# A change to a kernel

A Trainium2 kernel in Tile. Each change is traced through the code before it is run; then its result is given, and at the end why.

## The inputs

From the reference program:

~~~python
D_MODEL = 1024
BATCH = 1
SEQ = 512
DEPTH = 2
N_A_LAYERS = DEPTH // 2
N_B_LAYERS = DEPTH - N_A_LAYERS
GDN_HEADS = 8
GDN_DK = 128
GDN_DV = 128
GDN_QK_WIDTH = GDN_HEADS * GDN_DK
GDN_V_WIDTH = GDN_HEADS * GDN_DV
GDN_CONV = 4
GDN_CHUNK = 64
GDN_IN_WIDTH = 2 * GDN_QK_WIDTH + 2 * GDN_V_WIDTH + 2 * GDN_HEADS
FOX_HEADS = 16
FOX_HD = 64
FOX_WIDTH = FOX_HEADS * FOX_HD
FOX_QBLOCK = 128
KV_WIDTH = 2 * FOX_WIDTH + FOX_HEADS
D_FF = int(math.ceil(8 * D_MODEL / 3 / 256) * 256)
RMS_EPS = 1e-6
kernel_name = "yoco_gdn_fox_hybrid"
_drawn_inputs = setup_inputs
def setup_inputs(seed: int = 0) -> dict:
    key = jax.random.key(seed)
    ks = jax.random.split(key, 20)
    f32 = jnp.float32
    def w(k, shape, fan_in):
        return jax.random.normal(k, shape, f32) * (fan_in ** -0.5)
    def gain(k, shape):
        return 1.0 + 0.1 * jax.random.normal(k, shape, f32)
    x = jax.random.normal(ks[0], (BATCH, SEQ, D_MODEL), f32)
    a_init = jax.random.uniform(ks[9], (N_A_LAYERS, GDN_HEADS), f32, 1.0, 16.0)
    dt = jnp.exp(jax.random.uniform(ks[10], (N_A_LAYERS, GDN_HEADS), f32, math.log(1e-3), math.log(0.1)))
    return {
        "x": x,
        "pre_mix_norm": gain(ks[1], (DEPTH, D_MODEL)),
        "post_mix_norm": gain(ks[2], (DEPTH, D_MODEL)),
        "pre_ffn_norm": gain(ks[3], (DEPTH, D_MODEL)),
        "post_ffn_norm": gain(ks[4], (DEPTH, D_MODEL)),
        "w_ffn_in": w(ks[5], (DEPTH, D_MODEL, 2 * D_FF), D_MODEL),
        "w_ffn_out": w(ks[6], (DEPTH, D_FF, D_MODEL), D_FF),
        "gdn_w_in": w(ks[7], (N_A_LAYERS, D_MODEL, GDN_IN_WIDTH), D_MODEL),
        "gdn_conv": w(ks[8], (N_A_LAYERS, GDN_CONV, 2 * GDN_QK_WIDTH + GDN_V_WIDTH), GDN_CONV),
        "gdn_a_log": jnp.log(a_init),
        "gdn_dt_bias": dt + jnp.log(-jnp.expm1(-dt)),
        "gdn_out_norm": gain(ks[11], (N_A_LAYERS, GDN_DV)),
        "gdn_w_out": w(ks[12], (N_A_LAYERS, GDN_V_WIDTH, D_MODEL), GDN_V_WIDTH),
        "kv_norm": gain(ks[13], (D_MODEL,)),
        "w_kv": w(ks[14], (D_MODEL, KV_WIDTH), D_MODEL),
        "b_forget": 2.0 + 0.5 * jax.random.normal(ks[15], (FOX_HEADS,), f32),
        "fox_w_q": w(ks[16], (N_B_LAYERS, D_MODEL, FOX_WIDTH), D_MODEL),
        "fox_w_o": w(ks[17], (N_B_LAYERS, FOX_WIDTH, D_MODEL), FOX_WIDTH),
    }
def setup_inputs(seed=0):
    import zlib
    import numpy as np
    out = dict(_drawn_inputs(seed))
    spreads = {}
    factors = {}
    for name, (base, spread) in spreads.items():
        noise = np.random.default_rng([zlib.crc32(name.encode()), seed]).standard_normal(out[name].shape)
        drawn = base * np.exp(spread * noise) if base else spread * noise
        out[name] = __import__('jax').numpy.asarray(drawn.astype(out[name].dtype))
    for name, factor in factors.items():
        out[name] = (out[name] * factor).astype(out[name].dtype)
    return out
~~~

## The kernel

This version passes the check below. Parts that the changes do not touch are left out, as marked.

~~~python
from contextlib import ExitStack
import numpy as np
import concourse.bass as bass
import concourse.tile as tile
from concourse import mybir
from concourse._compat import with_exitstack
from concourse.tensor_handle import DRamTensorHandle, PSumTensorHandle, SBTensorHandle
F32 = mybir.dt.float32
F32R = mybir.dt.float32r
BF16 = mybir.dt.bfloat16
AF = mybir.ActivationFunctionType
ALU = mybir.AluOpType
AX = mybir.AxisListType
P = 128
T = 512
D = 1024
KT = D // P
NC = T // P
GH = 8
FH = 16
DFF = 2816
FT = DFF // P
EPS = 1e-6
NEG = -1e30
ORDERED = {mybir.EngineType.PE, mybir.EngineType.DVE, mybir.EngineType.Activation, mybir.EngineType.Pool,
           mybir.EngineType.SP}
SLACK = 0.1
NEVER = 1e9
class Tile:
    def __init__(self, tag, index, pool, shape, dt, name, kw):
        self.tag, self.index, self.name, self.tile = tag, index, name, None
        self.before, self.last, self.cells, self.uses, self.first = None, None, {}, [], None
        space = str(pool.space)
        handle = PSumTensorHandle if bass.MemoryType.PSUM in space else DRamTensorHandle if bass.MemoryType.DRAM in space else SBTensorHandle
        self.proto = handle(name, shape, dt).ap()
        self.make = lambda: pool.tile(shape, dt, name=name, **kw)
    def real(self):
        if self.tile is None:
            self.tile = self.make()
        return self.tile
class View:
    def __init__(self, tensor, steps, proto):
        self.tensor, self.steps, self.proto = tensor, steps, proto
    def __getattr__(self, name):
        if name in ("rearrange", "bitcast", "unsqueeze", "broadcast_to"):
            return lambda *a, **k: View(self.tensor, (*self.steps, (name, a, k)), getattr(self.proto, name)(*a, **k))
        return getattr(self.proto, name)
    def __getitem__(self, key):
        return View(self.tensor, (*self.steps, ("__getitem__", (key,), {})), self.proto[key])
    def real(self):
        v = self.tensor.real()
        for name, a, k in self.steps:
            v = getattr(v, name)(*a, **k)
        return v
    def cells(self):
        (row, n), *dims = self.proto.ap
        key = (self.proto.offset, self.proto.ap, self.proto.dtype)
        if key not in CELLS:
            b = 2 if self.proto.dtype == BF16 else 4
            at = np.zeros(1, int) + self.proto.offset % row
            for step, count in dims:
                at = (at[:, None] + step * np.arange(count)[None]).reshape(-1)
            cols = np.unique(at * b // 128)
            p0 = self.proto.offset // row
            CELLS[key] = [(q, int(c)) for q in range(p0 // 32, (p0 + n - 1) // 32 + 1) for c in cols]
        return CELLS[key]
CELLS = {}
class Item:
    def __init__(self, eng, call, op, args, kw, plan):
        self.eng, self.call, self.op, self.args, self.kw = eng, call, op, args, kw
        self.on = "SP" if op == "dma_start" else eng
        self.busy, self.late, self.shares, self.outs, self.ins, self.grid = plan.noted
        self.step = plan.step
    def issue(self):
        real = lambda v: v.real() if isinstance(v, View) else v
        self.call(*[real(v) for v in self.args], **{k: real(v) for k, v in self.kw.items()})
class Group:
    def __init__(self, index, item):
        self.index, self.on, self.items, self.busy = index, item.on, [item], item.busy
        self.late, self.shares, self.grid = item.late, item.shares, item.grid
        self.before, self.after = {}, {}
def change(old, new):
    if None in (old, new) or old == new:
        return 0.0
    return 0.09 if new[0] and not old[0] else 0.05 if old[1:] != new[1:] else 0.0
class Plan:
    def __init__(self):
        self.free = dict.fromkeys(("PE", "DVE", "ACT", "POOL", "SP"), 0.0)
        self.written, self.read = {}, {}
        self.base, self.tags, self.bufs, self.held = {}, {}, {}, set()
        self.shared, self.finish, self.grid = [], 0.0, None
        self.items, self.step = [], 0
    def now(self):
        return self.free["PE"]
    def idle_until(self, t):
        self.free["PE"] = max(self.free["PE"], t)
    def engine(self, eng, name):
        plan = self
        class Planned:
            def __getattr__(self, op):
                def emit(*args, **kw):
                    plan.note(name, op, args, kw)
                    plan.items.append(Item(name, getattr(eng, op), op, args, kw, plan))
                return emit
        return Planned()
    def tile(self, tag, bufs, pool, shape, dt, name):
        names = self.tags.setdefault(tag or name, [])
        self.bufs[tag or name] = bufs
        assert len(names) < bufs or names[-bufs].name not in self.held, (tag, names[-bufs].name)
        at = 0.0
# ... lines 111 to 121 left out
    def parts(ap):
        row, *dims = ap.ap
        lo = ap.offset % row[0] if row[0] else ap.offset
        hi = lo + sum(max(0, step) * (n - 1) for step, n in dims)
        return range(lo // P, hi // P + 1)
    def hold(self, t, on=True):
        (self.held.add if on else self.held.discard)(t.tensor.name)
    def drop(self, t):
        self.read[t.tensor.name] = {0: 0.0}
    def slot(self, tag):
        names = self.tags.get(tag, [])
        bufs = self.bufs.get(tag, 0)
        if len(names) < bufs or not bufs:
            return 0.0
        old = names[-bufs].name
        if not self.read.get(old) or old in self.held:
            return NEVER
        return max(v for d in (self.written, self.read) for v in d.get(old, {}).values())
    def ready(self, *aps):
        t = 0.0
        for ap in aps:
            name = ap.tensor.name
            d = self.written.get(name, {})
            t = max([t, self.base.get(name, 0.0)] + [d.get(i, 0.0) for i in self.parts(ap)])
        return t
# ... lines 147 to 150 left out
        psum = any(bass.MemoryType.PSUM in str(a.space) for a in ins)
# ... lines 152 to 244 left out
        same = g and it.on == "PE" == g.on and it.step == g.items[-1].step and it.grid == g.grid
# ... lines 246 to 252 left out
        def after(other, lat):
            if other is not g:
                follow[other] = max(follow.get(other, -1.0), lat)
# ... lines 256 to 314 left out
        at, e = best
# ... lines 316 to 355 left out
ROUNDS = 4
STAY = 0.0
LOG = []
# ... lines 359 to 379 left out
):
    nc = tc.nc
    plan = Plan()
    PE, DVE, ACT, POOL, SP = (
# ... lines 384 to 386 left out
    def pool(name, bufs=1, **kw):
        return ctx.enter_context(tc.tile_pool(name=name, bufs=bufs, **kw))
# ... lines 389 to 393 left out
    kpool = pool("work")
    spool = pool("small")
    psum = pool("psum", space=bass.MemoryType.PSUM)
    dram = pool("dram", space=bass.MemoryType.DRAM)
    counter = [0]
    def nm(s):
        counter[0] += 1
        return f"{s}_{counter[0]}"
    def t2(tag, bufs, dt=F32, p=None):
        return plan.tile(tag, bufs, (p or kpool), [P, T], dt, nm(tag))
    def a_tile():
        return t2("a", 8, p=apool)
    def w_tile():
        return t2("w", 8)
    def h_pair(dt=F32R):
        return plan.tile("h", 8, hpool, [P, 2, T], dt, nm("h"))
    def b_pair(dt=F32R):
        return plan.tile("b", 23, bpool, [P, 2, T], dt, nm("b"))
    def small(shape, tag, bufs, dt=F32):
        return plan.tile(tag, bufs, spool, shape, dt, nm(tag))
    def bank(tag, bufs):
        return plan.tile(tag, bufs, psum, [P, T], F32, nm(tag))
    def prj():
        return bank("prj", 3)
    def mid():
        return bank("mid", 2)
    def sm():
        return bank("sm", 2)
    def obank():
        return bank("ob", 1)
    def f(ap):
        return ap.bitcast(F32)
    def ck(c, n=P):
        return slice(c * n, (c + 1) * n)
    cst_sb = plan.tile(None, 1, const, [P, 2, P], F32, "cst_sb")
# ... lines 429 to 431 left out
    gains_sb = plan.tile(None, 1, const, [P, gains.shape[1]], F32, "gains_sb")
    heads_sb = plan.tile(None, 1, const, [P, 32], F32, "heads_sb")
    conv_sb = plan.tile(None, 1, const, [P, 24, 4], F32, "conv_sb")
    def gain(i, kt):
        return gains_sb[:, i * KT + kt : i * KT + kt + 1]
    PRE_MIX, POST_MIX, PRE_FFN, POST_FFN, KVN = 0, 2, 4, 6, 8
    onorm = gains_sb[:, 9 * KT : 9 * KT + 1]
    identb = plan.tile(None, 1, const, [P, P], BF16, "identb")
    negb = plan.tile(None, 1, const, [P, P], BF16, "negb")
    negq = plan.tile(None, 1, const, [P, P], BF16, "negq")
    SLR = plan.tile(None, 1, const, [P, P], F32R, "SLR")
    ones = plan.tile(None, 1, const, [P, P], F32, "ones")
    mhalf = plan.tile(None, 1, const, [P, NC], F32, "mhalf")
    phalf = plan.tile(None, 1, const, [P, NC], F32, "phalf")
    junk0 = plan.tile(None, 1, const, [P, 1], F32, "junk0")
# ... lines 447 to 449 left out
    def signal(name, after=0.0):
        signals[name] = max(plan.now(), current[0][5], plan.finish)
    def spawn(gen, prio=0.0):
        tasks.append([prio, len(tasks), plan.now(), gen, (), 0.0])
# ... lines 454 to 468 left out
        live = tasks
# ... lines 470 to 499 left out
    def land(pieces=1):
        i = len(landed)
        src, n, _, cols, _, _ = seq[i]
        t = plan.tile("wf", 4, wpool, [P, KT, P], F32, nm("wf"))
        landed.append(t)
        step = n // pieces
        return [lambda k=k: SP.dma_start(out=t[:, k : k + step, :cols], in_=src[:, k : k + step])
                for k in range(0, n, step)]
    def halve(pieces=1, act=ACT, dve=None):
# ... lines 509 to 513 left out
        else:
            hi = plan.tile("wh", 4, wpool, [P, KT, P], F32R, nm("wh"))
# ... lines 516 to 518 left out
        elif not thin:
            lo = plan.tile("wl", 4, wpool, [P, KT, P], F32R, nm("wl"))
# ... lines 521 to 528 left out
        def piece(k):
            a, h, l = (w[:, k : k + step, :cols] for w in (t, hi, lo))
            act.activation(h, a, AF.Copy)
            (dve or eng).tensor_tensor(out=l, in0=a, in1=f(h), op=ALU.subtract)
# ... lines 533 to 535 left out
    def landing():
        while len(landed) < min(used[0] + 5 + AHEAD, len(ready) + 4, len(seq)):
            for go in land():
                go()
    def next_halves():
        i = len(ready)
        landing()
        late = plan.free["DVE"] - plan.now()
        slow = late > 4.0 and used[0] < i and "n0.rs0" in signals
        for go in halve(dve=POOL if slow else DVE):
            go()
        landing()
        signal(f"half{i}")
    def halver():
        while len(ready) < len(seq):
            i = len(ready)
            if seq[i][5]:
                yield ("#b",)
            elif len(ring) > 3:
                yield (f"left{ring[-4]}",)
            yield (lambda: 0.0 if used[0] >= i else min(plan.free["DVE"], plan.free["POOL"]) - 0.4,)
            if len(ready) == i:
                next_halves()
    def calm(x=0.3):
        return lambda: plan.free["DVE"] - x
    def unit():
        i = used[0]
        used[0] += 1
        while len(ready) <= i:
            next_halves()
        landing()
        return ready[i]
    def spent(hi, n):
        i = index[hi.tensor.name]
        left[i] -= n
        if not left[i]:
            signals[f"left{i}"] = plan.now()
    MM = 0.216
    def product(ps, w, k, xp, first, last, tok=slice(0, T)):
        hi, lo = w
        PE.matmul(ps, lhsT=hi[:, k], rhs=xp[:, 0, tok], start=first, stop=False)
        PE.matmul(ps, lhsT=lo[:, k], rhs=xp[:, 0, tok], start=False, stop=False)
        PE.matmul(ps, lhsT=hi[:, k], rhs=xp[:, 1, tok], start=False, stop=last)
        spent(hi, tok.stop - tok.start)
    def thin_product(ps, w, k, xp):
        for i in range(2):
            PE.matmul(ps[0:32], lhsT=w[:, k], rhs=xp[:, i], start=k == 0 and i == 0, stop=k == KT - 1 and i == 1)
        spent(w, T)
    def products(ps, w, h, n=KT, first=True, last=True, tok=slice(0, T)):
        for k in range(n):
            yield (max(plan.base[ps.tensor.name], plan.ready(w[0][:, k], w[1][:, k], h[k][:, 0, tok], h[k][:, 1, tok])),)
            product(ps, w, k, h[k], first and k == 0, last and k == n - 1, tok)
    def split(pair, src):
        ACT.activation(pair[:, 0], src, AF.Copy)
        DVE.tensor_tensor(out=pair[:, 1], in0=src, in1=f(pair[:, 0]), op=ALU.subtract)
    HALF = (slice(0, T // 2), slice(T // 2, T))
    def accumulate(acc, src, k, tok, act=ACT, dve=DVE):
        sq = w_tile() if k else acc
        act.activation(sq[:, tok], src, AF.Square)
        if k:
            dve.tensor_tensor(out=acc[:, tok], in0=acc[:, tok], in1=sq[:, tok], op=ALU.add)
    def token_sums(ps, src, chunks):
        for c in chunks:
            PE.matmul(ps[:, c : c + 1], lhsT=src[:, ck(c)], rhs=ones[:, 0:1], start=True, stop=True)
    def token_rsqrt(acc, tok, r, use):
# ... lines 601 to 604 left out
        token_sums(ps, acc, cs)
        m = small([P, NC], "tokr", 4)
        DVE.tensor_scalar(out=m[:, sl], in0=ps[:, sl], scalar1=1.0 / D, scalar2=EPS, op0=ALU.mult, op1=ALU.add)
        POOL.tensor_tensor(out=r[:, sl], in0=m[:, sl], in1=mhalf[:, sl], op=ALU.pow)
# ... lines 609 to 613 left out
    def halves_of(x, k, sets, hs, tok, act=ACT, dve=DVE):
        for (g, _), h in zip(sets, hs):
            hi, lo, src = h[k][:, 0, tok], h[k][:, 1, tok], x[k][:, tok]
            act.activation(hi, src, AF.Copy, scale=gain(g, k))
            dve.scalar_tensor_tensor(out=lo, in0=src, scalar=gain(g, k), in1=f(hi), op0=ALU.mult, op1=ALU.subtract)
    class Norm:
        def __init__(self, name, sets):
            self.name, self.sets = name, sets
            self.h = [[alloc() for _ in range(KT)] for _, alloc in sets]
            self.acc, self.rs, self.r = w_tile(), w_tile(), small([P, NC], "tokn", 2)
        def factor(self, i, tok):
            def use(ps):
                ACT.activation(self.rs[:, tok], ps, AF.Copy)
            yield from token_rsqrt(self.acc, tok, self.r, use)
            signal(f"{self.name}.rs{i}")
    def boundary(i, x, mix, acc, g, norm):
        tok = HALF[i]
        r = small([P, NC], "tokp", 2)
        banks = []
        yield from token_rsqrt(acc, tok, r, banks.append)
# ... lines 634 to 647 left out
    def statistics(i, x, norm):
        tok = HALF[i]
        yield (calm(),)
        for k in range(KT):
            accumulate(norm.acc, x[k][:, tok], k, tok)
            yield (calm(),)
        yield from norm.factor(i, tok)
        if len(norm.sets) > 1:
            for k in range(KT):
                yield (calm(),)
                halves_of(x, k, norm.sets[1:], norm.h[1:], tok)
            signal(f"{norm.name}.g{i}")
    def mix_tiles():
        pairs = [b_pair(F32) for _ in range(KT // 2)]
        return [pairs[o // 2][:, o % 2] for o in range(KT)]
    def parts(n):
        return [range(k, min(k + KT, n)) for k in range(0, n, KT)]
# ... lines 665 to 669 left out
        def evac(o, ps, tok):
            if added:
                DVE.tensor_tensor(out=mix[o][:, tok], in0=ps[:, tok], in1=mix[o][:, tok], op=ALU.add)
                accumulate(acc, mix[o][:, tok], o, tok)
            else:
                accumulate(acc, ps[:, tok], o, tok)
                ACT.activation(mix[o][:, tok], ps[:, tok], AF.Copy)
# ... lines 677 to 709 left out
    TAIL = 3
    AHEAD = 3
    def add(w, eng, n=KT, cols=P, thin=False, ahead=False):
        seq.append((w, n, eng, cols, thin, ahead))
    def out_units(w, k0, nk, eng, tail=True):
        def one(o, e=None):
            for r in parts(nk):
                add(w[o][:, k0 + r[0] : k0 + r[-1] + 1], e or eng(), len(r))
        for o in range(KT - TAIL if tail else KT):
            one(o)
        if tail:
            for o in range(KT - TAIL, KT):
                one(o, DVE)
# ... lines 723 to 738 left out
    def set_aside(pss):
        raw = [b_pair(F32) for _ in range((len(pss) + 1) // 2)]
        raw = [raw[i // 2][:, i % 2] for i in range(len(pss))]
        for t, ps in zip(raw, pss):
            ACT.activation(t, ps, AF.Copy)
        return raw
# ... lines 745 to 758 left out
    def token_logits(ps, norm, dst, n=2):
        rows = w_tile()
        m = n * 16
        DVE.tensor_tensor(out=rows[0:m], in0=ps[0:m], in1=norm.rs[0:m], op=ALU.mult)
        yield ("done", "#sm")
        ps = sm()
        for c in range(NC):
            PE.transpose(ps[:, ck(c, m)], rows[0:m, ck(c)], ident[0:m, 0:m])
        part = ps[:, 0 : NC * m].rearrange("p (c i h) -> p c i h", i=n, h=16)
        DVE.tensor_copy(dst, part[:, :, 0])
        if n == 2:
            DVE.tensor_tensor(out=dst, in0=part[:, :, 1], in1=dst, op=ALU.add)
    def sc(name, dt=F32):
        return plan.tile(None, 1, const, [P, NC, GH], dt, name)
    beta, g, eG, eGn, egl, w_t, u_t, q_t = (sc(n) for n in ("beta", "g", "eG", "eGn", "egl", "w_t", "u_t", "q_t"))
    ghl = plan.tile(None, 1, const, [P, 2, NC, GH], F32R, "ghl")
    EG, KA, og = [], [], [None] * GH
    diag = []
    def blocks():
        return b_pair(F32).rearrange("p a (b c) -> p (a b) c", c=32)
    def gates(ps, n0):
        yield ("n0.rs0",)
        ba = small([P, NC, 16], "ba", 1)
        yield from token_logits(ps, n0, ba, 1)
        ealog = small([P, GH], "ealog", 1)
        ACT.activation(ealog, heads_sb[:, 0:8], AF.Exp)
        ta = small([P, NC, GH], "sp", 5)
        DVE.tensor_tensor(
            out=ta, in0=ba[:, :, 8:16], in1=heads_sb[:, 8:16].unsqueeze(1).broadcast_to([P, NC, GH]), op=ALU.add
        )
        softplus_parts(g, ta, lambda: small([P, NC, GH], "sp", 5), ACT, DVE)
        DVE.scalar_tensor_tensor(
            out=g, in0=g, scalar=-1.0, in1=ealog.unsqueeze(1).broadcast_to([P, NC, GH]), op0=ALU.mult, op1=ALU.mult
# ... lines 792 to 800 left out
        ps = sm()
        PE.matmul(ps[:, 0:32], lhsT=U, rhs=gflat, start=True, stop=True)
        PE.matmul(ps[:, 32:64], lhsT=ones, rhs=gflat, start=True, stop=True)
        ACT.activation(eG.rearrange("p c h -> p (c h)"), ps[:, 0:32], AF.Exp)
        DVE.tensor_scalar(out=eGn, in0=eG, scalar1=-1.0, scalar2=None, op0=ALU.mult)
        ACT.activation(egl.rearrange("p c h -> p (c h)"), ps[:, 32:64], AF.Exp)
        Ub = U.unsqueeze(1).unsqueeze(1).broadcast_to([P, 2, NC, P])
        def steps(hd):
            u2 = b_pair()
            DVE.tensor_tensor(
                out=u2.rearrange("p i (c t) -> p i c t", t=P), in0=Ub,
                in1=f(ghl)[:, :, :, hd : hd + 1].broadcast_to([P, 2, NC, P]), op=ALU.mult,
            )
            return u2
        u2 = [steps(0), steps(1)]
        for hd in range(GH):
            if hd % 2 == 0:
                EG.append(b_pair(F32))
            yield ("#mid", plan.ready(u2[hd]))
            ps = mid()
            PE.matmul(ps, lhsT=SLR, rhs=u2[hd][:, 0], start=True, stop=False)
            PE.matmul(ps, lhsT=SLR, rhs=u2[hd][:, 1], start=False, stop=False)
            PE.matmul(ps, lhsT=identb, rhs=negb.unsqueeze(1).broadcast_to([P, NC, P]), start=False, stop=True)
            ACT.activation(EG[hd // 2][:, hd % 2], ps, AF.Exp)
            if hd + 2 < GH:
                u2.append(steps(hd + 2))
        signal("E")
    def conv_taps(ps, rs, i, dst):
        raw = ps
        if rs is not None:
            yield ("#a",)
            raw = a_tile()
            DVE.tensor_tensor(out=raw, in0=ps, in1=rs, op=ALU.mult)
            plan.hold(ps, False)
        ACT.activation(dst, raw, AF.Copy, scale=conv_sb[:, i, 3:4])
        for s in (1, 2, 3):
            yield (calm(),)
            DVE.scalar_tensor_tensor(
                out=dst[:, s:], in0=raw[:, : T - s], scalar=conv_sb[:, i, 3 - s : 4 - s], in1=dst[:, s:],
                op0=ALU.mult, op1=ALU.add,
            )
        plan.hold(ps, False)
    def k_post(hd, ps, rs):
        kT = KA[hd // 2][0][:, hd % 2]
        AT = KA[hd // 2][1][:, hd % 2]
        yield ("n0.rs0",) if rs is not None else (calm(),)
        yield from conv_taps(ps, rs, 8 + hd, kT)
        yield ("E",)
        ACT.activation(kT, kT, AF.Silu)
        yield ("#a",)
        sq = a_tile()
        ACT.activation(sq, kT, AF.Square)
        yield (plan.ready(sq), "#sm")
        ps2 = sm()
        token_sums(ps2, sq, range(NC))
        se = small([P, NC], "se", 2)
        DVE.tensor_scalar(out=se, in0=ps2[:, 0:NC], scalar1=EPS, scalar2=None, op0=ALU.add)
        POOL.tensor_tensor(out=u_t[:, :, hd], in0=se, in1=phalf, op=ALU.pow)
        DVE.reciprocal(out=w_t[:, :, hd], in_=se)
        DVE.tensor_tensor(out=w_t[:, :, hd], in0=w_t[:, :, hd], in1=beta[:, :, hd], op=ALU.mult)
        yield ("#mid",)
        ps = mid()
        for c in range(NC):
            PE.matmul(ps[:, ck(c)], lhsT=kT[:, ck(c)], rhs=kT[:, ck(c)], start=True, stop=True)
        DVE.tensor_tensor(out=AT, in0=ps, in1=EG[hd // 2][:, hd % 2], op=ALU.mult)
        for c in range(NC):
            ACT.activation(AT[:, ck(c)], AT[:, ck(c)], AF.Copy, scale=w_t[:, c, hd : hd + 1])
        for b in range(4):
            rows = slice(b * 32, b * 32 + 32)
            src = AT[rows].rearrange("p (c t) -> p c t", t=P)[:, :, b * 32 : b * 32 + 32]
            dst = diag[0][rows, hd * 4 : hd * 4 + 4]
            if b % 2:
                DVE.tensor_copy(dst, src)
            else:
                ACT.activation(dst, src, AF.Copy)
        signal(f"A{hd}")
    def inverse():
        yield tuple(f"A{hd}" for hd in range(GH))
        A_l = blocks()
        DVE.transpose(A_l.rearrange("p s c -> p c s"), diag[0].rearrange("p g c -> p c g"))
        Tl = blocks()
        DVE.memset(Tl, 0.0)
        DVE.memset(Tl.rearrange("p a b -> p (a b)")[:, 0 : 32 * 32 : 33], 1.0)
        yield ("done",)
        for s in range(31):
            n, m = 31 - s, s + 1
            pr = small([P, 256], "pr", 1)[:, : n * m].rearrange("p (n m) -> p n m", m=m)
            DVE.tensor_tensor(
                out=pr, in0=A_l[:, s, s + 1 :].unsqueeze(2).broadcast_to([P, n, m]),
                in1=Tl[:, s : s + 1, 0:m].broadcast_to([P, n, m]), op=ALU.mult,
            )
            DVE.tensor_tensor(out=Tl[:, s + 1 :, 0:m], in0=Tl[:, s + 1 :, 0:m], in1=pr, op=ALU.subtract)
            yield ("done",)
        TTd = blocks()
        DVE.transpose(TTd.rearrange("p g c -> p c g"), Tl)
        Td = blocks()
        DVE.transpose(Td.rearrange("p g s -> p s g"), Tl.rearrange("p c s -> p s c"))
        yield ("done",)
        for q in range(4):
            into_place(q, TTd)
            spawn(merge(q, Td), -2.5)
            yield (calm(),)
    def into_place(q, TTd):
        AT2 = KA[q][1].rearrange("p h (c t) -> p (h c) t", t=P)
        for b in range(4):
            rows = slice(b * 32, b * 32 + 32)
            DVE.tensor_copy(AT2[rows, :, b * 32 : b * 32 + 32], TTd[rows, q * 8 : q * 8 + 8])
    def merge(q, Td):
        if q:
            yield (f"o{2 * q - 2}",)
        tn = a_tile().rearrange("p (c s) -> p c s", s=64)
        POOL.memset(tn[0:32, :, 32:64], 0.0)
        AT2 = KA[q][1].rearrange("p h (c t) -> p (h c) t", t=P)
        gs = slice(q * 8, q * 8 + 8)
        for b in range(3):
            rows = slice(b * 32, b * 32 + 32)
            o = 32 if b == 1 else 0
            ACT.activation(tn[rows, :, o : o + 32], Td[rows, gs], AF.Copy)
        yield ("done", "#mid")
        X = w_tile().rearrange("p (g s) -> p g s", s=64)
        ps = mid().rearrange("p (g s) -> p g s", s=64)
        for g8 in range(8):
            for p0 in (0, 64):
                PE.matmul(ps[p0 + 32 : p0 + 64, g8, 0:32], lhsT=AT2[p0 : p0 + 32, g8, p0 + 32 : p0 + 64],
                          rhs=tn[p0 : p0 + 32, g8, 0:32], start=True, stop=True)
        for p0 in (0, 64):
            DVE.tensor_copy(X[p0 + 32 : p0 + 64, :, 0:32], ps[p0 + 32 : p0 + 64, :, 0:32])
        yield ("done", "#mid")
        ps = mid().rearrange("p (g s) -> p g s", s=64)
        for g8 in range(8):
            for p0 in (0, 64):
                PE.matmul(ps[p0 : p0 + 32, g8, 0:32], lhsT=X[p0 + 32 : p0 + 64, g8, 0:32],
                          rhs=AT2[p0 + 32 : p0 + 64, g8, p0 + 32 : p0 + 64], start=True, stop=True)
            PE.matmul(ps[32:64, g8, 0:32], lhsT=AT2[32:64, g8, 32:64], rhs=X[32:64, g8, 0:32], start=True, stop=True)
        for p0 in (0, 64):
            ACT.activation(AT2[p0 : p0 + 32, :, p0 + 32 : p0 + 64], ps[p0 : p0 + 32, :, 0:32], AF.Copy, scale=-1.0)
        ACT.activation(tn[32:64, :, 0:32], ps[32:64, :, 0:32], AF.Copy, scale=-1.0)
        yield ("done", "#mid")
        ps = mid().rearrange("p (g s) -> p g s", s=64)
        for g8 in range(8):
            PE.matmul(ps[64:128, g8], lhsT=AT2[0:64, g8, 64:128], rhs=tn[0:64, g8], start=True, stop=True)
        X = w_tile().rearrange("p (g s) -> p g s", s=64)
        DVE.tensor_copy(X[64:128], ps[64:128])
        yield ("done", "#mid")
        ps = mid().rearrange("p (g s) -> p g s", s=64)
        for g8 in range(8):
            PE.matmul(ps[0:64, g8], lhsT=X[64:128, g8], rhs=AT2[64:128, g8, 64:128], start=True, stop=True)
        ACT.activation(AT2[0:64, :, 64:128], ps[0:64], AF.Copy, scale=-1.0)
        signal(f"T{q}")
    Q, V, Z = {}, {}, []
    def q_post(hd, ps, rs):
        kT, E = KA[hd // 2][0][:, hd % 2], EG[hd // 2][:, hd % 2]
        pq = b_pair(F32)
        qT, PT = pq[:, 0], pq[:, 1]
        Q[hd] = (qT, PT)
        yield (calm(),)
        yield from conv_taps(ps, rs, hd, qT)
        ACT.activation(qT, qT, AF.Silu)
        yield ("#a",)
        sq = a_tile()
        ACT.activation(sq, qT, AF.Square)
        yield (plan.ready(qT), "#mid")
        ps = mid()
        for c in range(NC):
            PE.matmul(ps[:, ck(c)], lhsT=kT[:, ck(c)], rhs=qT[:, ck(c)], start=True, stop=True)
        DVE.tensor_tensor(out=PT, in0=ps, in1=E, op=ALU.mult)
        yield (plan.ready(sq), "#sm")
        ps = sm()
        token_sums(ps, sq, range(NC))
        DVE.tensor_scalar(
            out=q_t[:, :, hd], in0=ps[:, 0:NC], scalar1=EPS * P, scalar2=EPS * EPS * P, op0=ALU.mult, op1=ALU.add
        )
        signal(f"q{hd}")
    def v_post(hd, ps, rs):
        yield (calm(), "#a")
        vT = a_tile()
        yield from conv_taps(ps, rs, 16 + hd, vT)
        ACT.activation(vT, vT, AF.Silu)
        yield ("done", "#mid")
        ps = mid()
        for c in range(NC):
            PE.transpose(ps[:, ck(c)], vT[:, ck(c)], ident)
        vu = w_tile()
        for c in range(NC):
            ACT.activation(vu[:, ck(c)], ps[:, ck(c)], AF.Copy, scale=u_t[:, c, hd : hd + 1])
        V[hd] = vu
        signal(f"v{hd}", 2.0)
    def z_post(hd, ps, rs):
        if hd % 2 == 0:
            Z.append(b_pair(F32))
        zs = Z[hd // 2][:, hd % 2]
        if rs is not None:
            DVE.tensor_tensor(out=zs, in0=ps, in1=rs, op=ALU.mult)
            plan.hold(ps, False)
        yield ("E",)
        ACT.activation(zs, ps if rs is None else zs, AF.Silu)
        plan.hold(ps, False)
        signal(f"z{hd}", 2.0)
    def recurrence(hd):
        kT, AT, E = KA[hd // 2][0][:, hd % 2], KA[hd // 2][1][:, hd % 2], EG[hd // 2][:, hd % 2]
        yield (f"T{hd // 2}", f"q{hd}", f"v{hd}") + ((f"s{hd - 1}",) if hd else ()) + ("#mid",)
        qT, PT = Q[hd]
        vu = V[hd]
        ps = mid()
        for c in range(NC - 1):
            PE.transpose(ps[:, ck(c)], kT[:, ck(c)], ident)
        kd = w_tile()
        for c in range(NC - 1):
            DVE.tensor_scalar(
                out=kd[:, ck(c)], in0=ps[:, ck(c)], scalar1=E[:, c * P + P - 1 : c * P + P], scalar2=None, op0=ALU.mult
            )
        ms = small([P, NC], "ms", 2)
        junk = small([P, P], "junk", 1)
        o = w_tile()
        S = None
        for c in range(NC):
            rhs = vu[:, ck(c)]
            if S is not None:
                yield (plan.ready(S), "#sm", "#ob")
                ps = sm()
                PE.matmul(ps[:, :P], lhsT=kT[:, ck(c)], rhs=S, start=True, stop=True)
                rhs = small([P, P], "rhs", 2)
                DVE.scalar_tensor_tensor(
                    out=rhs, in0=ps[:, :P], scalar=eGn[:, c, hd : hd + 1], in1=vu[:, ck(c)], op0=ALU.mult, op1=ALU.add
                )
                ps = obank()
                PE.matmul(ps[:, :P], lhsT=qT[:, ck(c)], rhs=S, start=True, stop=True)
                ACT.activation(o[:, ck(c)], ps[:, :P], AF.Copy, scale=eG[:, c, hd : hd + 1])
            yield (plan.ready(rhs), "#sm")
            ps = sm()
            PE.matmul(ps[:, :P], lhsT=AT[:, ck(c)], rhs=rhs, start=True, stop=True)
            y = small([P, P], "y", 2)
            ACT.activation(y, ps[:, :P], AF.Copy, scale=w_t[:, c, hd : hd + 1])
            yield (plan.ready(y), "#sm", "#ob")
            if c < NC - 1:
                ps = sm()
                PE.matmul(ps[:, :P], lhsT=kd[:, ck(c)], rhs=y, start=True, stop=True)
                S2 = small([P, P], "S", 3)
                if S is None:
                    DVE.tensor_copy(S2, ps[:, :P])
                else:
                    DVE.scalar_tensor_tensor(
                        out=S2, in0=S, scalar=egl[:, c, hd : hd + 1], in1=ps[:, :P], op0=ALU.mult, op1=ALU.add
                    )
            ps = obank()
            PE.matmul(ps[:, :P], lhsT=PT[:, ck(c)], rhs=y, start=True, stop=True)
            if S is None:
                DVE.tensor_copy(o[:, ck(c)], ps[:, :P])
            else:
                DVE.tensor_tensor(out=o[:, ck(c)], in0=ps[:, :P], in1=o[:, ck(c)], op=ALU.add)
            ACT.activation(junk, o[:, ck(c)], AF.Square, accum_out=ms[:, c : c + 1])
            S = S2
        signal(f"s{hd}")
        DVE.scalar_tensor_tensor(
            out=ms, in0=ms, scalar=1.0 / P, in1=q_t[:, :, hd], op0=ALU.mult, op1=ALU.add
        )
        fo = small([P, NC], "fo", 2)
        POOL.tensor_tensor(out=fo, in0=ms, in1=mhalf, op=ALU.pow)
        for c in range(NC):
            DVE.tensor_scalar(out=o[:, ck(c)], in0=o[:, ck(c)], scalar1=fo[:, c : c + 1], scalar2=None, op0=ALU.mult)
        signal(f"o{hd}", 0.0)
        yield (f"z{hd}", "done", "#mid")
        ps = mid()
        for c in range(NC):
            PE.transpose(ps[:, ck(c)], o[:, ck(c)], ident)
        t = a_tile()
        DVE.scalar_tensor_tensor(out=t, in0=ps, scalar=onorm, in1=Z[hd // 2][:, hd % 2], op0=ALU.mult, op1=ALU.mult)
        og[hd] = b_pair()
        yield (calm(),)
        split(og[hd], t)
        signal(f"og{hd}", 2.0)
    F1 = FT - KT
    def ffn_main(x, layer, norm, norm_of=None):
        h = norm.h[0]
        acts = []
        held = {}
        mix = None
        def done(j, ps):
            if j % 2 == 0:
                s = w_tile()
                DVE.tensor_tensor(out=s, in0=ps, in1=norm.rs, op=ALU.mult)
                ACT.activation(s, s, AF.Silu)
                held[0] = s
            else:
                u = w_tile()
                DVE.tensor_tensor(out=u, in0=ps, in1=norm.rs, op=ALU.mult)
                DVE.tensor_tensor(out=u, in0=u, in1=held[0], op=ALU.mult)
                a = b_pair()
                split(a, u)
                acts.append(a)
        raw = yield from first_units(norm)
        wait = f"{norm.name}.rs1"
        todo = list(enumerate(raw))
        for j in range(len(raw), 2 * (F1 if norm_of else FT)):
            yield ("#prj",)
            ps = prj()
            yield from products(ps, unit(), h)
            if j < len(raw) + 2 and signals.get(wait, 1e9) > plan.now():
                todo.append((j, *set_aside([ps])))
                continue
            todo.append((j, ps))
            yield (wait,)
            for e in todo:
                done(*e)
            todo = []
        if not norm_of:
            return (yield from last_products(acts, x))
        mix = mix_tiles()
        for o in range(KT):
            yield ("#prj",)
            ps = prj()
            for r in parts(F1):
                yield from products(ps, unit(), [acts[k] for k in r], len(r), r[0] == 0, r[-1] == F1 - 1)
            ACT.activation(mix[o], ps, AF.Copy)
        del acts[:]
        for j in range(2 * F1, 2 * FT):
            yield ("#prj",)
            ps = prj()
            yield from products(ps, unit(), h)
            done(j, ps)
        return (yield from out_products(acts, POST_FFN + layer, (), lambda: x, norm_of, mix))
    def turned(x, xt):
        for c in range(NC):
            for i in range(2):
                yield (calm(), "#mid")
                ps = mid()
                for k in range(KT // 2):
                    PE.transpose(ps[:, ck(k)], x[i * KT // 2 + k][:, ck(c)], ident)
                ACT.activation(xt[c][:, i], ps, AF.Copy)
    def last_products(ops, x):
        xt = [h_pair(F32) for _ in range(NC)]
        row = h_pair(F32)
        SP.dma_start(out=row, in_=gain_row)
        mix = [h_pair(F32) for _ in range(NC // 2)]
        mean = small([P, NC], "mean", 1)
        spawn(turned(x, xt), -1)
        def sums(c, ps):
            t = small([P, 1], "ss", 4)
            ACT.activation(w_tile(), ps, AF.Square, accum_out=t)
            return t
        def first_half(c, ps):
            m = mix[c // 2][:, c % 2]
            t = sums(c, ps)
            DVE.tensor_tensor(out=m, in0=ps, in1=row[:, 0], op=ALU.mult)
            DVE.tensor_scalar(out=mean[:, c : c + 1], in0=t, scalar1=1.0 / D, scalar2=EPS, op0=ALU.mult, op1=ALU.add)
        def second_half(c, ps):
            m = w_tile()
            t = sums(c, ps)
            DVE.tensor_tensor(out=m, in0=ps, in1=row[:, 1], op=ALU.mult)
            r = small([P, 1], "rr", 4)
            DVE.scalar_tensor_tensor(out=r, in0=t, scalar=1.0 / D, in1=mean[:, c : c + 1], op0=ALU.mult, op1=ALU.add)
            POOL.tensor_tensor(out=r, in0=r, in1=mhalf[:, 0:1], op=ALU.pow)
            for i, a in enumerate((mix[c // 2][:, c % 2], m)):
                o = xt[c][:, i]
                DVE.scalar_tensor_tensor(out=o, in0=a, scalar=r, in1=o, op0=ALU.mult, op1=ALU.add)
                SP.dma_start(out=out[:, c, i * T : i * T + T], in_=o)
        for i, use in enumerate((first_half, second_half)):
            pss = []
            for c in range(NC):
                if i:
                    yield ("#mid" if c < 2 else "#sm",)
                    pss.append(mid() if c < 2 else sm())
                else:
                    yield ("#prj" if c < 3 else "#ob",)
                    pss.append(prj() if c < 3 else obank())
            for us in [[u] for u in range(FT // 2 - 3)] + [list(range(FT // 2 - 3, FT // 2))]:
                ws = [unit() for _ in us]
                for c in range(NC):
                    for u, w in zip(us, ws):
                        for j in range(2):
                            hi, lo = (v.rearrange("p (a b) c -> p a (b c)", a=2)[:, j] for v in w)
                            k = 2 * u + j
                            yield (plan.ready(hi, lo, ops[k][:, 0, ck(c)], ops[k][:, 1, ck(c)]),)
                            for n, (x2, m) in enumerate(((0, hi), (0, lo), (1, hi))):
                                PE.matmul(pss[c], lhsT=ops[k][:, x2, ck(c)], rhs=m,
                                          start=k == 0 and n == 0, stop=k == FT - 1 and n == 2)
                            spent(w[0], T)
                    if us[-1] == FT // 2 - 1:
                        use(c, pss[c])
    spf = plan.tile(None, 1, const, [P, NC, FH], F32, "spf")
    oT = [None] * (FH // 2)
    K, Qf, Vf = {}, {}, {}
    crow = [None]
    def forget(ps, norm):
        fl = small([P, NC, FH], "fl", 2)
        yield from token_logits(ps, norm, fl)
        DVE.scalar_tensor_tensor(
            out=fl, in0=fl, scalar=-1.0, in1=heads_sb[:, 16:32].unsqueeze(1).broadcast_to([P, NC, FH]),
            op0=ALU.mult, op1=ALU.subtract,
        )
        softplus_parts(spf, fl, lambda: small([P, NC, FH], "sp2", 4))
        yield ("done", "#sm")
        ps = sm()
        PE.matmul(ps[:, : NC * FH], lhsT=U, rhs=spf.rearrange("p c h -> p (c h)"), start=True, stop=False)
        for c in range(NC - 1):
            PE.matmul(ps[:, (c + 1) * FH : NC * FH], lhsT=ones, rhs=spf[:, c : c + 1].broadcast_to([P, NC - 1 - c, FH]),
                      start=False, stop=c == NC - 2)
        ncum = small([P, NC, FH], "fl", 2)
        DVE.tensor_copy(ncum.rearrange("p c h -> p (c h)"), ps[:, : NC * FH])
        yield ("done", "#mid")
        ps = mid()
        for c in range(NC):
            PE.transpose(ps[0:FH, ck(c)], ncum[:, c], ident)
        rows = b_pair()
        split(rows[0:FH], ps[0:FH])
        crow[0] = plan.tile(None, 1, dram, [FH, 2, T], F32, "crow")
        SP.dma_start(out=crow[0], in_=f(rows[0:FH]))
        signal("crow")
    HEAD = (slice(0, 64), slice(64, 128))
    def operand_tiles():
        for par in range(2):
            pairs = [h_pair(), h_pair()]
            ones_q, gates_k = (list(t[:, j] for j in range(2)) for t in pairs)
            for j in range(2):
                POOL.memset(f(ones_q[j]), 0.0)
                POOL.memset(f(gates_k[j]), 0.0)
                o = 64 * (1 - j)
                POOL.memset(f(ones_q[j][o : o + 2]), 1.0)
            QZ.append(ones_q)
            KL.append(gates_k)
    QZ, KL = [], []
    def fk_post(pr, ps, rs):
        kf = w_tile()
        DVE.tensor_tensor(out=kf, in0=ps, in1=rs, op=ALU.mult)
        yield ("crow",) + ((f"as{pr - 2}",) if pr > 1 else ())
        kk = b_pair()
        kl = KL[pr % 2]
        for j in range(2):
            o = 64 * (1 - j)
            SP.dma_start(out=f(kl[j][o : o + 2]), in_=crow[0][2 * pr + j])
            ACT.activation(kk[HEAD[j], j], kf[HEAD[j]], AF.Copy)
            ACT.activation(kk[HEAD[1 - j], j], kf[HEAD[j]], AF.Copy)
            DVE.tensor_tensor(out=kl[j][HEAD[j]], in0=kf[HEAD[j]], in1=f(kk[HEAD[j], j]), op=ALU.subtract)
        K[pr] = kk
        signal(f"fk{pr}", 4.0)
    def fq_post(pr, ps, rs):
        qf = w_tile()
        DVE.scalar_tensor_tensor(out=qf, in0=ps, scalar=0.125, in1=rs, op0=ALU.mult, op1=ALU.mult)
        qq = b_pair()
        for j in range(2):
            ACT.activation(qq[HEAD[j], j], qf[HEAD[j]], AF.Copy)
            DVE.tensor_tensor(out=qq[HEAD[1 - j], j], in0=qf[HEAD[j]], in1=f(qq[HEAD[j], j]), op=ALU.subtract)
        Qf[pr] = qq
        signal(f"fq{pr}", 3.5)
# ... lines 1245 to 1265 left out
    def attention(pr):
# ... lines 1267 to 1272 left out
        for i in reversed(range(NC)):
            n = (i + 1) * P
            pp = b_pair(F32)
            m = small([P, 8], "m", 4)
            pss = []
            for j in range(2):
# ... lines 1279 to 1321 left out
    def eng():
        phase[0] += 1
        return POOL if phase[0] % 3 == 0 else DVE
    def eng_mix():
        phase[0] += 1
        return DVE if phase[0] % 3 == 0 else POOL
    GDN_ORDER = [("k", i) for i in range(5)] + [("z", 0), ("k", 5), ("z", 1), ("k", 6), ("z", 2), ("k", 7)]
    GDN_ORDER += [("z", i) for i in range(3, GH)]
    for hd in range(GH):
        GDN_ORDER += [("q", hd), ("v", hd)]
    for kind, hd in GDN_ORDER:
# ... lines 1333 to 1336 left out
    def ffn_units(layer):
        if layer:
            for j in range(2 * FT):
                add(w_ffn_in[layer, j], DVE, ahead=j < AHEAD)
            for u in range(FT):
                add(w_down[u], DVE)
            return
        for i in range(2):
            for j in range(2 * F1 * i, 2 * (FT if i else F1)):
                add(w_ffn_in[layer, j], DVE if j < 4 else eng(), ahead=j < AHEAD)
            out_units(w_ffn_out[layer], F1 * i, FT - F1 if i else F1, eng, i == 1)
# ... lines 1348 to 1397 left out
        def first_factor():
            yield from n0.factor(0, full)
# ... lines 1400 to 1414 left out
        def operand():
            return (hs, None) if signals.get("n0.s", NEVER) <= plan.now() + 1.0 else (n0.h[0], n0.rs)
# ... lines 1417 to 1421 left out
        for kind, hd in GDN_ORDER:
# ... lines 1423 to 1444 left out
        def reload():
            for k in range(KT):
                t = a_tile()
                ACT.dma_start(out=t, in_=xT[:, k])
                x.append(t)
        yield tuple(f"og{i}" for i in range(GH - 1))
        def get_x():
            if not x:
                reload()
            return x
# ... lines 1455 to 1467 left out
        def queries():
            yield ("n2.rs1", "n2.g0", "n2.g1")
            for pr, t in enumerate(qs):
                fq_post(pr, t, n2.rs)
                yield (calm(),)
# ... lines 1473 to 1499 left out
def layout(x, pre_mix_norm, post_mix_norm, pre_ffn_norm, post_ffn_norm, w_ffn_in, w_ffn_out, gdn_w_in, gdn_conv,
           gdn_a_log, gdn_dt_bias, gdn_out_norm, gdn_w_out, kv_norm, w_kv, b_forget, fox_w_q, fox_w_o):
    c = np.ascontiguousarray
    def cols(w):
        k, m = w.shape
        return c(w.reshape(k // P, P, m // P, P).transpose(2, 1, 0, 3))
    def parts(v):
        return v.reshape(-1, P).T
    def rep(v):
        return np.broadcast_to(v[None], (P, v.shape[0]))
# ... lines 1510 to 1512 left out
    cst = np.stack([s == t, s <= t, s > t, np.where(s > t, NEG, 0.0), np.where(s < t, NEG, 0.0)]).astype(np.float32).transpose(1, 0, 2)
    small = np.stack([gdn_w_in[0][:, 4 * D :], w_kv[:, 2 * D :]])
    ffn_in = []
    for w in w_ffn_in:
        b = cols(w)
        ffn_in.append(np.stack([b[:FT], b[FT:]], 1).reshape(2 * FT, P, KT, P))
    return {
# ... lines 1520 to 1523 left out
        "heads": c(np.concatenate([rep(gdn_a_log[0]), rep(gdn_dt_bias[0]), rep(b_forget)], 1)),
        "w_small": c(small.reshape(2, KT, P, 16).transpose(0, 2, 1, 3)),
        "w_gdn": cols(gdn_w_in[0][:, : 4 * D]),
        "w_gdn_out": cols(gdn_w_out[0]),
# ... lines 1528 to 1536 left out
def program(arrays):
    import concourse.bacc as bacc
    nc = bacc.Bacc("TRN2", target_bir_lowering=False, num_devices=1, dynamic_dma_scratch_size=2048)
    args = [
        nc.dram_tensor(f"in_{n}_dram", a.shape, mybir.dt.from_np(a.dtype), kind="ExternalInput").ap()
        for n, a in arrays.items()
    ]
    args.append(nc.dram_tensor("out_0_dram", (P, NC, D), F32, kind="ExternalOutput").ap())
    with tile.TileContext(nc) as tc:
        trunk(tc, *args)
    return nc
def kernel(**inputs):
    from concourse.bass_utils import run_bass_kernel_spmd
    arrays = layout(**{n: np.asarray(a) for n, a in inputs.items()})
    nc = program(arrays)
    r = run_bass_kernel_spmd(nc, [{f"in_{n}_dram": a for n, a in arrays.items()}], core_ids=[0])
    got = r.results[0]["out_0_dram"]
    return np.ascontiguousarray(got.transpose(1, 0, 2).reshape(1, T, D))
~~~

## The check

Each version is built for the chip and then run in the instruction-level simulator with its race detector on. The run must end, and the outputs must be finite and agree with the reference within bounds. A version can fail by a data race, a semaphore race, a deadlock, NaN or inf, wrong values, a read of memory that it has not written, or a refusal by the build. The simulator fills memory that was never written with NaN and refuses most reads of bytes that still belong to an earlier tile. Tile gives a tile its slot at its first write; tiles of one tag take their slots in the order in which the code first writes them, while other ready work may be reordered; a deadlock over slots is found when the kernel is built. The race detector takes semaphore waits and drains, with what follows from them, as order. Queue order serves between TensorE's matmuls and transposes, except in the row-tile case below; on another engine it does not order a compute instruction's write after an earlier compute instruction's read, whatever the distance. It also counts as data races, when nothing orders them, two engines on one PSUM bank and 32-partition quadrant, reads included; two matmuls from different row tiles of one tiling mode into one bank and quadrant; and two Pool instructions in which different Q7 cores both read or both write the same 16 partitions, the cores being counted from each operand's start partition. A wait on an engine's compute instruction covers its earlier compute instructions. Most reads of SBUF or PSUM bytes last written under another tensor's name are refused, padding included.

## Change 1, to the kernel above

~~~diff
--- before.py
+++ after.py
@@ -998,7 +998,7 @@
         signal(f"z{hd}", 2.0)
     def recurrence(hd):
         kT, AT, E = KA[hd // 2][0][:, hd % 2], KA[hd // 2][1][:, hd % 2], EG[hd // 2][:, hd % 2]
-        yield (f"T{hd // 2}", f"q{hd}", f"v{hd}") + ((f"s{hd - 1}",) if hd else ()) + ("#mid",)
+        yield (f"T{hd // 2}", f"q{hd}", f"v{hd}") + ((f"s{hd - 2}",) if hd > 1 else ()) + ("#mid",)
         qT, PT = Q[hd]
         vu = V[hd]
         ps = mid()
@@ -1009,8 +1009,8 @@
             DVE.tensor_scalar(
                 out=kd[:, ck(c)], in0=ps[:, ck(c)], scalar1=E[:, c * P + P - 1 : c * P + P], scalar2=None, op0=ALU.mult
             )
-        ms = small([P, NC], "ms", 2)
-        junk = small([P, P], "junk", 1)
+        ms = small([P, NC], "ms", 3)
+        junk = small([P, P], "junk", 2)
         o = w_tile()
         S = None
         for c in range(NC):
@@ -1019,7 +1019,7 @@
                 yield (plan.ready(S), "#sm", "#ob")
                 ps = sm()
                 PE.matmul(ps[:, :P], lhsT=kT[:, ck(c)], rhs=S, start=True, stop=True)
-                rhs = small([P, P], "rhs", 2)
+                rhs = small([P, P], "rhs", 3)
                 DVE.scalar_tensor_tensor(
                     out=rhs, in0=ps[:, :P], scalar=eGn[:, c, hd : hd + 1], in1=vu[:, ck(c)], op0=ALU.mult, op1=ALU.add
                 )
@@ -1029,13 +1029,13 @@
             yield (plan.ready(rhs), "#sm")
             ps = sm()
             PE.matmul(ps[:, :P], lhsT=AT[:, ck(c)], rhs=rhs, start=True, stop=True)
-            y = small([P, P], "y", 2)
+            y = small([P, P], "y", 3)
             ACT.activation(y, ps[:, :P], AF.Copy, scale=w_t[:, c, hd : hd + 1])
             yield (plan.ready(y), "#sm", "#ob")
             if c < NC - 1:
                 ps = sm()
                 PE.matmul(ps[:, :P], lhsT=kd[:, ck(c)], rhs=y, start=True, stop=True)
-                S2 = small([P, P], "S", 3)
+                S2 = small([P, P], "S", 5)
                 if S is None:
                     DVE.tensor_copy(S2, ps[:, :P])
                 else:
~~~

### Trace

1. The diff, hunk by hunk.
 - The opening yield of `recurrence`: the condition `s{hd-1}` becomes `s{hd-2}` for `hd > 1`. Heads 0 and 1 now wait on no other head.
 - Tag `ms` [128,4] goes 2 to 3; tag `junk` [128,128] goes 1 to 2.
 - Tag `rhs` goes 2 to 3.
 - Tag `y` goes 2 to 3; tag `S` goes 3 to 5.
 PSUM tags (`mid` 2, `sm` 2, `ob` 1) and `w` 8 stay. Two heads may now interleave.

2. The gate. Head 0 needs T0, q0, v0; head 1 needs T0, q1, v1; head 2 needs T1, q2, v2, s0; head 7 needs T3, q7, v7, s5. `merge(q)` yields on `o{2q-2}`, so T1 needs o0, which head 0 signals itself. No cycle runs through these names. Does head 1 read anything head 0 makes? `S = None` and `S2` are local to each generator, and `kT`, `AT`, `E`, `vu` are indexed by head. The state belongs to one head, so the values stay the same.

3. PSUM. Can two heads hold `sm` or `ob` across a yield? After `yield (plan.ready(S), "#sm", "#ob")`, `ps = sm()` is read by the `rhs` instruction and `ps = obank()` by `ACT.activation(o[:, ck(c)], ...)` before the next yield. The `y` bank is read in its own segment, and so are the `S2` and `PT` banks. The opening `mid()` is drained by the `kd` loop before any yield. No bank is carried over, so the single `ob` bank cannot be held by one head while another needs it. Tile orders engines sharing a bank.

4. `junk` and `ms`. Head 0 takes slot 0 and head 1 slot 1. Head 2's `junk` goes back to slot 0 only after `signal("s0")`, which follows head 0's last `AF.Square, accum_out=`. Head 3's `ms` comes after s1. If head 1 ended before head 0, head 3 would still wait for T1, and so for o0. After the signal, `ms` is scaled and read by the Pool pow with no yield between. Closed.

5. `y` and `rhs`, 3 slots each. Each crosses one yield: `y` is read by the `kd` and `PT` matmuls of the next segment. With heads A and B alternating, y(A,0), y(B,0), y(A,1) fit. A fourth `y` before A reads its own needs B to pass three chunks while A passes none. A then waits only for data and for `#sm`/`#ob`, which B hands back every segment. The picking rule is in `run`, left out, so this is unlikely but not excluded.

6. `S`, 5 slots, 3 allocations per head (c = 0, 1, 2). S(A,c) is last read by A's next `S2`. B adds at most 3 meanwhile, so that next one is the fifth tile. A sixth would need a third head, which waits for `s{hd-2}`; only the tail of head A-1 followed by tiles of A+1 could exceed it, with A stalled throughout. The step 5 condition again.

7. `w`, 8 slots, ungated and unchanged. Per head: `vu`, `kd`, `o`; per later pair two `X`. Possible order: vu0, vu1, kd0, o0, kd1, o1, vu2, X, X, vu3, kd2, o2. The eighth tile after vu1 is vu3, which can take a slot only once an earlier `w` tile has had its last read. Is that worse than before? Head 1's pair now comes earlier, but head 1 also ends earlier, and the number of tiles per head is unchanged. For o1, the following kd3 needs s1, and o1 is read after `yield (f"z{hd}", "done", "#mid")`. The margin depends on v_post's lead, set by left-out lines. Not closed, though nothing printed forces a cycle.

8. Space in bytes per partition. b 23*4096 = 94208; h 32768; a 16384; w 16384; wf, wh, wl 49152: 208896 in all. Printed constants come to about 5280 and printed small tags to about 8448 before the change, giving 222624. The Trainium skill gives 224 KiB active less the descriptor scratch, here 2048: 227328, leaving about 4704. Growth: S 1024, y 512, rhs 512, junk 512, ms 32 = 2592. About 2112 remain for tags in left-out lines (`attention`, `halve`), which cannot be summed. Printed lines fit.

9. Engine rules. No instruction is new. DVE ops still take at most one PSUM operand, and Pool touches only SBUF tiles `ms`, `mhalf`, `fo`. Same-engine reuse of `junk` is ordered by Tile.

10. Weighing. No race or value fault follows. The open risks are a slot cycle over `w` under a changed schedule, then space. The riskiest new access is head hd+2's reuse of the `junk` slots, closed by `s{hd}` being signalled after the older head's last chunk. The forecast is a pass, with deadlock as the main alternative.

Verdict before the run: it passes the check (chance of passing: 60 in 100).

### Result

The version passed the check. It also gave the right result on a Trainium2 chip.

## Why change 1 passed

A near version deadlocked:

~~~text
DeadlockException: Deadlock detected!
Tile wf_395_1847 (needed by I-1848, InstDMACopy from kernel.py::76) is waiting for a slot of tag 'wf' of pool 'weights' (bufs=4); all of that tag's slots are held by wf_252_1480, wf_267_1543, wf_277_1684, wf_370_1717.
Tile junk_309_1793 (needed by I-1795, InstActivation from kernel.py::76) is waiting for a slot of tag 'junk' of pool 'small' (bufs=1); all of that tag's slots are held by junk_302_1760.
Tile ob_336_1823 (needed by I-1824, InstMatmult from kernel.py::76) is waiting for a slot of tag 'ob' of pool 'psum' (bufs=1); all of that tag's slots are held by ob_331_1809.
[cut]
~~~

From that version to this one:

~~~diff
--- before.py
+++ after.py
@@ -1011,5 +1011,5 @@
             )
         ms = small([P, NC], "ms", 3)
-        junk = small([P, P], "junk", 1)
+        junk = small([P, P], "junk", 2)
         o = w_tile()
         S = None
~~~

The easiest place to break was `junk`, written by `ACT.activation(junk, o[:, ck(c)], AF.Square, accum_out=ms[:, c : c + 1])` in every chunk of a head. Each `recurrence` allocates one `junk` before its chunk loop and writes it until chunk 3. With `s{hd - 2}` as the gate, two heads may be open together, so the later head's first square can be written between two squares of the earlier head.

With one slot, the second head's `junk` cannot take the slot until the first head's last square is done. Scalar instructions queued around it then close a cycle. The near version shows this: `junk_309_1793` waits while `junk_302_1760` holds the only slot; its message also has `ob_336_1823` waiting on `ob_331_1809`. The `wf` line is likely a consequence; the cut message does not give the whole cycle.

The line that keeps the change right is `junk = small([P, P], "junk", 2)`. Two open heads hold one slot each, and a third starts only after `signal(f"s{hd}")` of the head two before it, which the code places after that head's last square. The rule, slots bound at first write in code order and a slot cycle found at build, comes from the check's text and the message.

The trace in hindsight. Step 4 decided it: two `junk` slots for two open heads, the third gated by `s{hd-2}`. Step 3 is right that no bank crosses a yield, but its conclusion that the `ob` bank cannot be held while another needs it is too strong: the near version has the same banks, and its message shows `ob_336_1823` waiting for `ob_331_1809`. Step 6 is right that a sixth `S` needs a third head: A-1 can add up to three after S(A,0), and A+1, gated by s{A-1}, three more, while A is stalled. Its slip is that S(A,2) has no next `S2`; it is last read by the `qT` matmul of chunk 3. Steps 5, 6 and 7 leaned on left-out scheduling, step 8 on unseen tags; the pass settles those doubts for the build and simulator.

To carry over. When a gate is loosened so that two generators overlap, count for every tag held across yields how many are live at once, and check that its `bufs` covers them and, where that count relies on the gate, that the gate's signal follows the last use.
